# A change to a kernel

A Trainium2 kernel in raw Bass. Each change is traced through the code before it is run; then its result is given, and at the end why.

## The inputs

From the reference program:

~~~python
D_MODEL = 1024
BATCH = 1
SEQ = 2048
DEPTH = 1
DEC_BATCH = 8
DEC_SEQ = 8
PAST_LEN = 4096
PAGE_SIZE = 128
SSM_WIDTH = D_MODEL // 2
SSM_GROUP = 16
N_SSM_GROUPS = SSM_WIDTH // SSM_GROUP
SSM_STATE = 64
ATTN_WIDTH = D_MODEL - SSM_WIDTH
HEAD_DIM = 64
N_HEADS = ATTN_WIDTH // HEAD_DIM
N_KV_HEADS = 2
GQA = N_HEADS // N_KV_HEADS
KV_WIDTH = N_KV_HEADS * HEAD_DIM
IN_WIDTH = SSM_WIDTH + ATTN_WIDTH + 2 * KV_WIDTH
WINDOW = 128
BLOCK = 128
NUM_BUCKETS = 32
MAX_DISTANCE = 128
N_EXPERT_GROUPS = 4
EXPERTS_PER_GROUP = 4
N_EXPERTS = N_EXPERT_GROUPS * EXPERTS_PER_GROUP
TOP_K = 2
D_EXPERT = 256
N_MOD = 6
EPS = 1e-6
NEG_INF = -1e30
kernel_name = "hymba_s5_swa_sink_hmoe_decode_step"
~~~

The reference program's inputs, by name, type and shape:

~~~text
x_prompt: float32 [1, 2048, 1024]
x_sample: float32 [8, 8, 1024]
cache_k: float32 [1, 8, 128, 2, 64]
cache_v: float32 [1, 8, 128, 2, 64]
state_ssm_re: float32 [1, 8, 32, 64]
state_ssm_im: float32 [1, 8, 32, 64]
c_prompt: float32 [1, 1024]
c_sample: float32 [8, 1024]
rel_bias_table: float32 [32, 8]
w_ada: float32 [1, 1024, 6144]
b_ada: float32 [1, 6144]
g_pre_mix: float32 [1, 1024]
g_post_mix: float32 [1, 1024]
g_pre_ffn: float32 [1, 1024]
g_post_ffn: float32 [1, 1024]
w_in: float32 [1, 1024, 1280]
ssm_lam_re: float32 [1, 32, 64]
ssm_lam_im: float32 [1, 32, 64]
ssm_log_dt: float32 [1, 32]
ssm_b_re: float32 [1, 32, 64, 16]
ssm_b_im: float32 [1, 32, 64, 16]
ssm_c_re: float32 [1, 32, 16, 64]
ssm_c_im: float32 [1, 32, 16, 64]
ssm_d: float32 [1, 512]
w_glu: float32 [1, 512, 512]
b_glu: float32 [1, 512]
attn_sinks: float32 [1, 8]
g_ssm_out: float32 [1, 512]
g_attn_out: float32 [1, 512]
w_out: float32 [1, 1024, 1024]
w_group_router: float32 [1, 1024, 4]
b_group_router: float32 [1, 4]
w_expert_router: float32 [1, 1024, 4, 4]
b_expert_router: float32 [1, 4, 4]
w_exp_gate: float32 [1, 16, 1024, 256]
w_exp_up: float32 [1, 16, 1024, 256]
w_exp_down: float32 [1, 16, 256, 1024]
~~~

## The kernel

This version passes the check below. Parts that the changes do not touch are left out, as marked.

~~~python
import math
from contextlib import ExitStack
import numpy as np
import concourse.bass as bass
from concourse import mybir
F32 = mybir.dt.float32
F32R = mybir.dt.float32r
BF16 = mybir.dt.bfloat16
I32 = mybir.dt.int32
U32 = mybir.dt.uint32
ALU = mybir.AluOpType
ACT = mybir.ActivationFunctionType
AX = mybir.AxisListType
P = 128
D = 1024
KD = D // P
SEQ = 2048
DB, DT = 8, 8
NS = DB * DT
NPT = SEQ // P
NT = NPT + 1
TOK = NT * P
SW = 512
AW = 512
KVW = 128
INW = SW + AW + 2 * KVW
# ... lines 27 to 30 left out
WIN = 128
NBUCKET = 32
NH, NKV, GQ = 8, 2, 4
NE, EPG, NEG_ = 16, 4, 4
DE = 256
EPS = 1e-6
MASKED = -1e30
class Semaphores:
    def __init__(self, nc):
        self.nc, self.held = nc, []
    def __enter__(self):
        return self
    def get(self, name):
        self.held.append(self.nc.alloc_semaphore(name=name))
        return self.held[-1]
    def clear(self):
        self.nc.clear_and_free_semaphores(self.held)
# ... lines 48 to 51 left out
class Stage:
    def __init__(self, nc, top, tag):
        self.nc, self.top, self.tag, self.stack = nc, top, tag, ExitStack()
    def __enter__(self):
        return self
    def __exit__(self, *a):
        self.stack.close()
    def sb(self, name, shape, dt=F32):
        return self.stack.enter_context(self.nc.sbuf_tensor(f"{self.tag}_{name}", shape, dt))
    def ps(self, name, shape, dt=F32):
        return self.stack.enter_context(self.nc.psum_tensor(f"{self.tag}_{name}", shape, dt))
    def sem(self, name):
        return self.top.get(f"{self.tag}_{name}")
# ... lines 65 to 72 stand in the diff
        self.wgu, self.wd, self.o = own("wgu", 0, [P, 12 * D]), own("wd", 12, [P, 6 * D]), own("o", 18, [P, 2, D])
    def fence(self, s):
        s.sb("below", [P, (self.at + s.nc.sbuf_base // -32 * 32) // 4])
# ... lines 76 to 81 stand in the diff
        for e in experts:
            for half, name in enumerate(("w_exp_gate", "w_exp_up")):
                view = T[name].rearrange("a e (k p) f -> p (a e) k f", p=P)
                sp.dma_start(slots[:, e, :, half * DE:(half + 1) * DE], view[:, e, :, :]).then_inc(self.first_gu[e], 16)
class Steps:
    def __init__(self, eng, sem):
        self.eng, self.sem, self.base, self.n = eng, sem, 0, 0
# ... lines 89 to 95 left out
def three_products(nc, out, hi, lo, w_hi, w_lo, first, final):
    nc.tensor.matmul(out, hi, w_hi, start=first, stop=False)
    nc.tensor.matmul(out, hi, w_lo, start=False, stop=False)
    return nc.tensor.matmul(out, lo, w_hi, start=False, stop=final)
def mod_row(T, row, r=0, n=P):
    return T["mods"][r, row, :].partition_broadcast(n)
def load_sample_mod(eng, T, dst, row, arrived):
    for b in range(2 * DB):
        eng.dma_start(dst[b * DT:(b + 1) * DT, :], mod_row(T, row, 1 + b % DB, DT)).then_inc(arrived, 16)
# ... lines 105 to 124 left out
def front(nc, T, top, cT):
    with Stage(nc, top, "fr") as s:
# ... lines 127 to 131 left out
        hi, lo = (hl[:, :, n, :].rearrange("p b (k n) -> p b k n", k=KD) for n in range(2))
# ... lines 133 to 135 left out
        E = s.sb("E", [P, 3 * 1024])
        raw = [io[:, 0, :], io[:, 1, :], E[:, 0:INW], E[:, INW:2 * INW]] + [w_bufs[:, n, 0:INW] for n in range(4)]
# ... lines 138 to 149 left out
        ident, junk = s.sb("ident", [P, P]), s.sb("junk", [P, D], BF16)
# ... lines 151 to 167 left out
        (c_loaded, cleared, consts, c_ready, cT_done, cT_ready, mod_mm, mod_done, folded, params, bc_in, flipped) = (
            s.sem(n) for n in ("c_loaded", "cleared", "consts", "c_ready", "cT_done", "cT_ready", "mod_mm", "mod_done", "folded", "params", "bc_in", "flipped"))
# ... lines 170 to 173 left out
        rounded, rest = s.sem("rounded"), s.sem("rest")
        x_in = [s.sem("x_even"), s.sem("x_odd")]
# ... lines 176 to 276 left out
        def _(pool):
# ... lines 278 to 284 left out
            for h in range(2):
                at = 64 + 32 * h
# ... lines 287 to 821 left out
class AttentionBias:
    def __init__(self, s, banks):
        self.tab, self.wide, self.hot = s.sb("tab", [NBUCKET + 1, NH]), s.sb("wide", [NBUCKET + 1, NH, P]), s.sb("hot", [NBUCKET + 1, BW])
        self.rows, self.banks = s.sb("rows", [P, NH, BW]), banks
        self.loaded, self.masked, self.widened, self.done, self.moved = (s.sem(n) for n in ("tab_loaded", "masked", "widened", "bias_done", "bias_moved"))
# ... lines 827 to 849 left out
class AttentionFirst:
    def __init__(self, held):
        sb = held.sb
        self.ident, self.sink, self.bias = sb("ident", [P, P]), sb("sink", [P, NH]), sb("bias", [P, NH, 2 * WIN])
        self.qk = sb("qk", [P, 2, AW + KVW])
        self.arrived, self.kv_stored, self.scan_stored = held.sem("first"), held.sem("kv_stored"), held.sem("scan_stored")
# ... lines 856 to 871 left out
class ScanResults:
    def __init__(self, s, stored):
        sb = s.sb
        self.fin, self.fins, self.mod = sb("fin", [NG, P]), sb("fins", [P, 2, P]), sb("mod", [P, 2, 512])
        self.u, self.us = sb("u", [P, 2, L, SW]), sb("us", [DB, L, SW])
        self.y, self.ys = sb("y", [P, 2, L, SW]), sb("ys", [DB, L, SW])
        self.stored = stored
# ... lines 879 to 899 left out
    def all_stored(self, eng):
        eng.wait_ge(self.stored, 23 * 16)
U5 = 4
def s5(nc, T, top, cT, first, proj_stored):
    with Stage(nc, top, "s5") as s:
        ident, swap = first.ident, s.sb("swap", [P, P])
# ... lines 906 to 911 left out
        A, B = s.sb("A", [P, 2, NCH + DB]), s.sb("B", [P, 2, NCH])
# ... lines 913 to 926 left out
        w_in, mod_mm, mod_done, cleared, consts, folded = (
# ... lines 928 to 940 left out
        def _(sp):
# ... lines 942 to 949 left out
            def load_w(n):
# ... lines 951 to 953 left out
                width = 1024 if half else 2048
# ... lines 955 to 1033 left out
        def _(pe):
# ... lines 1035 to 1053 left out
            def back(g):
# ... lines 1055 to 1057 left out
                nc.tensor.matmul(ps_v[:, 0:NCH + DB], R(q, "T"), uT[:, q, :], start=True, stop=False)
# ... lines 1059 to 1062 left out
                nc.tensor.matmul(ps_v[:, 0:NCH + DB], R(q, "M"), A[:, par, :], start=False, stop=True).then_inc(y_done, 1)
            def unflip(g):
# ... lines 1065 to 1068 left out
                nc.tensor.transpose(ps_y[0:DB, 2 * P:3 * P], yT[:, g % 2, NCH:], ident[:, :]).then_inc(y_flipped, 1)
# ... lines 1070 to 1077 left out
            def modulate(n):
# ... lines 1079 to 1083 left out
                width = 512 if n < KD else 256
# ... lines 1085 to 1103 left out
        def _(pool):
# ... lines 1105 to 1107 left out
            for n, width in enumerate((512, 256)):
                for a in range(4):
                    c = (n + 1) * 2048 + a * width
                    pool.dma_start(mod[32 * a:32 * a + NRW, n, 0:width], T["b_ada"][:, c:c + width].partition_broadcast(NRW)).then_inc(consts, 16)
            for h in range(2):
                pool.dma_start(gains[32 * h:32 * h + NRW, 0, :], T["g_post_mix"][:, h * 512:(h + 1) * 512].partition_broadcast(NRW)).then_inc(consts, 16)
            for a in range(4):
                pool.dma_start(gains[32 * a:32 * a + NRW, 1, 0:256], T["g_pre_ffn"][:, a * 256:(a + 1) * 256].partition_broadcast(NRW)).then_inc(consts, 16)
# ... lines 1116 to 1126 left out
        def _(dve):
# ... lines 1128 to 1133 left out
            def turn(g):
# ... lines 1135 to 1138 left out
                vec.tensor_copy(uT[:, q, :], ps_u[:, :, :].rearrange("p i n -> p (i n)")[:, 0:NCH + DB]).then_inc(uT_ready, 1)
            def scan(g):
# ... lines 1141 to 1150 left out
                vec.tensor_copy(ss[:, :, g:g + 1], ps_s[:, par, NCH:NCH + DB].unsqueeze(2)).then_inc(turned, 1)
# ... lines 1152 to 1160 left out
            def modulation(n):
                dve.wait_ge(mod_mm, (n + 1) * KD)
                dve.wait_ge(consts, 14 * 16)
                width = 256 if n else 512
                vec.tensor_tensor(mod[:, n, 0:width], ps_f[:, 0:width], mod[:, n, 0:width], ALU.add).then_inc(mod_done, 1)
# ... lines 1166 to 1184 left out
NR = NEG_ + NE
RG = 32
class MixingWeights:
    def __init__(self, held, plan):
        sb = held.sb
        self.w_rt, self.b_rt = sb("w_rt", [P, KD, RG]), sb("b_rt", [P, NR])
        self.b_glu, self.g_s, self.g_a = sb("b_glu", [P, SW]), sb("g_s", [P, SW]), sb("g_a", [P, AW])
        self.mod = sb("mod", [P, 2, 3, D])
        at = -(-held.nc.sbuf_base // 32) * 32
        area = sb("area", [P, 2 * (2 + KD), D], F32R)
        plan.place(held.nc, area, at)
        self.hi, self.lo = area[:, 0:2 + KD, :], area[:, 2 + KD:, :]
        self.glu_hi, self.glu_lo = (a[:, 0:2, :].rearrange("p a (b n) -> p (a b) n", b=2) for a in (self.hi, self.lo))
        self.out_hi, self.out_lo = (a[:, 2:, :] for a in (self.hi, self.lo))
# ... lines 1199 to 1204 stand in the diff
            sp.dma_start(dst[:, :], T[name][0, :].partition_broadcast(P)).then_inc(self.rows_in, 16)
        for r in range(3):
# ... lines 1207 to 1211 left out
    def load_raw(self, pool, T, k):
        dst, arrived = self.raw[:, k % 2, :], self.odd if k % 2 else self.even
# ... lines 1214 to 1217 left out
    def split(self, nc, pool, T, first, early):
# ... lines 1219 to 1224 left out
        early.clear()
        for k in range(2 + KD):
            pool.wait_ge(self.odd if k % 2 else self.even, (k // 2 + 1) * 16)
            nc.gpsimd.tensor_copy(self.hi[:, k, :], self.raw[:, k % 2, :]).then_inc(self.rounded, 1)
            pool.wait_ge(self.rounded, k + 1)
            nc.gpsimd.tensor_tensor(self.lo[:, k, :], self.raw[:, k % 2, :], self.hi[:, k, :].bitcast(F32), ALU.subtract).then_inc(self.rest, 1)
            pool.wait_ge(self.rest, k + 1)
            if k < KD:
                self.load_raw(pool, T, k + 2)
        self.load(pool, T)
        pool.wait_ge(self.smods, 3 * 2 * DB * 16)
# ... lines 1236 to 1252 stand in the diff
        mx, nm, ds = s.sb("mx", [P, 2, NH]), s.sb("nm", [P, 2, NH]), s.sb("ds", [P, 2, NH])
        sm, es, rd = s.sb("sm", [P, 2, NH]), s.sb("es", [P, 2, NH]), s.sb("rd", [P, 2, NH])
# ... lines 1255 to 1262 stand in the diff
        (in_even, in_odd, sunk, q_flipped, k_flipped, q_moved, k_moved, summed, o_moved, scored, biased, negated, shifted, exped, es_ready, turned, pt_a, pt_v,
         attended, den, rden, o_out, st_even, st_odd) = (s.sem(n) for n in (
# ... lines 1265 to 1270 stand in the diff
        av = T["attn"].rearrange("(n p) d -> p n d", p=P)
        LASTP = len(ORDER) - 1
        tile_in, tile_out = (in_even, in_odd), (st_even, st_odd)
        blocks_of = lambda t: (1,) if t == 0 else (0, 1)
        @blk.sync
        def _(sp):
            def load(t):
                sp.wait_ge(k_flipped, PLACE[t - 2] + 1)
                sp.dma_start(qk[:, t % 2, :], pv[:, t, 0:AW + KVW]).then_inc(tile_in[t % 2], 16)
            def store(p):
                sp.wait_ge(o_out, p + 1)
                if ORDER[p] == "S":
                    sp.dma_start(T["attn_s"], s_o).then_inc(s_stored, 16)
                else:
                    t = ORDER[p]
                    sp.dma_start(av[:, t, :], o[:, t % 2, :]).then_inc(tile_out[t % 2], 16)
            sp.dma_start(v[:, :, :], pv[:, 0:NPT, AW + KVW:]).then_inc(v_in, 16)
# ... lines 1288 to 1292 left out
            sp.dma_start(s_qkv[0:NS, :], new[:, SW:]).then_inc(s_loaded, 16)
            sp.dma_start(s_vn[:, :, :], new[:, SW + AW + KVW:].rearrange("(b t) c -> t b c", t=DT)).then_inc(s_loaded, 16)
            for kv in range(NKV):
                for g in range(GQ):
                    sp.dma_start(s_bias[g * DT:(g + 1) * DT, kv, :], bias_view(T, DT, kv * GQ + g, KEYS)).then_inc(s_biases, 16)
            load(3)
            sp.dma_start(s_kc[:, :, :], T["cache_k"].rearrange("a b w h d -> w (a b) (h d)")).then_inc(s_loaded, 16)
            sp.dma_start(s_vc[:, :, :], T["cache_v"].rearrange("a b w h d -> w (a b) (h d)")).then_inc(s_loaded, 16)
            sp.wait_ge(s_biases, NH * 16)
            for n in range(1, 4):
                sp.dma_start(s_bias[n * G4:(n + 1) * G4, :, :], s_bias[0:G4, :, :]).then_inc(s_copied, 16)
            for p in range(LASTP + 1):
# ... lines 1305 to 1310 stand in the diff
        @blk.gpsimd
        def _(pool):
            mw.split(nc, pool, T, first, early)
        @blk.scalar
        def _(act):
            A = nc.scalar.activation
            def queries(p):
                act.wait_ge(q_flipped, p + 1)
                if ORDER[p] == "S":
                    A(s_qT[:, :, :, :].rearrange("p b g t -> p g b t"), ps_q[:, 0:GQ * NS].rearrange("p (g b t) -> p g b t", g=GQ, b=DB), ACT.Copy, scale=HD ** -0.5)
                    A(s_kT[:, :, WIN:], ps_q[:, GQ * NS:(GQ + 1) * NS].rearrange("p (b t) -> p b t", b=DB), ACT.Copy)
# ... lines 1322 to 1324 left out
                else:
                    A(qT[:, ORDER[p] % 2, :, :].rearrange("p g n -> p (g n)"), ps_q[:, :], ACT.Copy, scale=HD ** -0.5).then_inc(q_moved, 1)
            def sums(p):
                if ORDER[p] != "S":
                    act.wait_ge(summed, DONE[p])
                    A(oT[:, :], ps_o[:, :], ACT.Copy).then_inc(o_moved, 1)
# ... lines 1331 to 1344 left out
            def probs(p, half):
                act.wait_ge(turned, 2 * p + half + 1)
                if ORDER[p] == "S":
                    n = 2 * half
                    A(s_pn[:, n, :], ps_t[0:DT, 0, P:2 * P], ACT.Copy)
                    A(s_pc[:, n, :], ps_t[:, 0, 0:P], ACT.Copy).then_inc(pt_a, 1)
# ... lines 1351 to 1356 stand in the diff
                exps(0, 0, kv)
            for p in range(LASTP + 1):
                if p:
                    sums(p - 1)
# ... lines 1361 to 1366 stand in the diff
                    exps(p + 1, 0, 0)
                probs(p, 1)
                if p < LASTP:
# ... lines 1370 to 1376 stand in the diff
            vec.tensor_scalar(nsink[:, :], sink[:, :], -1.0, None, ALU.mult).then_inc(sunk, 1)
            def keys(p):
                dve.wait_ge(k_flipped, p + 1)
                if ORDER[p] == "S":
                    vec.tensor_copy(s_kT[:, :, 0:WIN], ps_t[:, :, :].rearrange("p b (c n) -> p (b c) n", c=4)).then_inc(k_moved, 1)
                else:
                    vec.tensor_copy(kT[:, ORDER[p] * P:(ORDER[p] + 1) * P], ps_t[:, 0, 0:P]).then_inc(k_moved, 1)
            def maxima(p, half):
# ... lines 1385 to 1399 left out
                else:
                    k0 = WIN * blocks_of(ORDER[p])[0]
                    for h in HEADS[half]:
                        at = h % 2 * 2 * WIN
# ... lines 1404 to 1423 left out
            def weights(p):
# ... lines 1425 to 1429 left out
            def out(p):
# ... lines 1431 to 1440 left out
                else:
                    t = ORDER[p]
                    if t >= 2:
# ... lines 1444 to 1449 stand in the diff
            maxima(0, 1)
            for p in range(LASTP + 1):
                if p < LASTP:
                    maxima(p + 1, 0)
# ... lines 1454 to 1465 stand in the diff
            def flip_q(p):
                if ORDER[p] != "S":
# ... lines 1468 to 1474 left out
                    for g in range(GQ):
# ... lines 1476 to 1496 left out
            def scores(p, half):
# ... lines 1498 to 1508 left out
                else:
                    t = ORDER[p]
                    k0 = WIN * blocks_of(t)[0]
                    for g in range(2):
                        for kv in range(NKV):
                            rows, h = slice(kv * HD, (kv + 1) * HD), kv * GQ + 2 * half + g
                            at = g * 2 * WIN
# ... lines 1516 to 1518 left out
            def turn(p, half):
# ... lines 1520 to 1529 left out
                else:
                    for n, h in enumerate(HEADS[half]):
                        for k in blocks_of(ORDER[p]):
                            at = (n % 2 * 2 + k) * P
# ... lines 1534 to 1574 left out
            for p in range(LASTP + 1):
# ... lines 1576 to 1578 left out
                if p < LASTP:
                    scores(p + 1, 1)
                if p + 2 <= LASTP:
# ... lines 1582 to 1586 left out
                if p + 2 <= LASTP:
                    flip_k(p + 2)
# ... lines 1589 to 1601 stand in the diff
        hc, hT = s.sb("hc", [P, 2, D]), s.sb("hT", [P, KD, P], F32R)
        tmp, hn, hnT = s.sb("tmp", [P, D]), s.sb("hn", [P, 2, D]), s.sb("hnT", [P, KD, P])
        lT, fold_m = s.sb("lT", [P, P]), s.sb("fold_m", [P, NR])
# ... lines 1605 to 1618 stand in the diff
                self.last = isinstance(i, int) and self.t == LAST
            def sem(self, name):
                return S[f"{name}_{'odd' if self.par else 'even'}"]
        def run(eng, step, pairs=HALF - 1):
            around = lambda i, k: [Tile(i, k + d) if not isinstance(i, int) or 0 <= i * 2 + k + d <= LAST else None for d in (-2, -1, 0, 1, 2)]
# ... lines 1624 to 1631 left out
        yv, av, x2v, hnv = tiles(T["y"]), tiles(T["attn"]), tiles(T["x2"]), tiles(T["hn2"])[:, :, 0:D]
        xp = T["x_prompt"].rearrange("a (n p) d -> p (a n) d", p=P)
        xs = T["x_sample"].rearrange("b t d -> (b t) d")
# ... lines 1635 to 1643 stand in the diff
                        rows = slice(h * NS, (h + 1) * NS)
                        sp.dma_start(y[rows, u.par, :], T["y"][SEQ:SEQ + NS, :]).then_inc(u.sem("in"), 16)
                        sp.dma_start(at[rows, u.par, :], T["attn"][SEQ:SEQ + NS, :]).then_inc(u.sem("in"), 16)
                else:
                    sp.dma_start(y[:, u.par, :].unsqueeze(1), yv[:, bass.ds(u.t, 1), :]).then_inc(u.sem("in"), 16)
                    sp.dma_start(at[:, u.par, :].unsqueeze(1), av[:, bass.ds(u.t, 1), :]).then_inc(u.sem("in"), 16)
# ... lines 1650 to 1662 left out
            def step(before2, before, tile, after, after2):
                if after2:
                    load_ya(after2)
                if before:
                    store(before)
                    clear(before.t)
                    if after:
# ... lines 1670 to 1678 stand in the diff
                old, new = (T[n].rearrange("a b w h d -> (a b) w (h d)") for n in (f"cache_{name}", f"o_{name}_sample"))
                sp.dma_start(new[:, 0:WIN - DT, :], old[:, DT:WIN, :]).then_inc(S["kept"], 16)
            clear(LAST)
            clear(NT)
            sp.dma_start(plan.rc[:, :], T["rconst"]).then_inc(S["kept"], 16)
            sp.dma_start(plan.before[:, :], T["before"]).then_inc(S["kept"], 16)
            for b in range(2):
                for h in range(NH):
                    row, c = SEQ + b * 4 * DT, h * HD
                    src = T["attn_s"].rearrange("(b g t) c -> b g t c", b=4, g=GQ)[:, h % GQ, :, (b * NKV + h // GQ) * HD:(b * NKV + h // GQ + 1) * HD]
                    sp.dma_start(T["attn"][row:row + 4 * DT, c:c + HD].rearrange("(b t) d -> b t d", b=4), src).then_inc(S["spread"], 16)
# ... lines 1690 to 1699 left out
        def _(pool):
            nc.gpsimd.memset(half[:, :], -0.5).then_inc(S["halved"], 1)
            pool.wait_ge(S["halved"], 1)
            def power(u, src, col, n, scales, part, ready):
                pool.wait_ge(S[src], u.t + 1)
                pool.sem_inc(S["passed"], 1)
# ... lines 1706 to 1725 left out
        def _(act):
            A = nc.scalar.activation
            def gelu(u):
                act.wait_ge(u.sem("in"), (HALF + 2) * 32 if u.last else u.q * 32 + 32)
                A(sq[:, :], y[:, u.par, :], ACT.Square).then_inc(S["sq_ready"], 1)
                act.wait_ge(S["w_ready"], u.t + 1)
                A(th1[:, :], gw[:, :], ACT.Tanh).then_inc(S["th1_ready"], 1)
            def square_attn(u):
                A(j4[:, :], at[:, u.par, :], ACT.Square, accum_out=st[:, u.par, 5:6]).then_inc(S["ss5"], 1)
            def glu(u):
                act.wait_ge(S["glu_used"], u.t + 2)
                A(th2[:, :], gv[:, :], ACT.Tanh, scale=0.5).then_inc(S["th2_ready"], 1)
                act.wait_ge(S["o_ready"], u.t + 1)
                A(j3[:, :], o4[:, :], ACT.Square, accum_out=st[:, u.par, 4:5]).then_inc(S["ss34"], 1)
            def square_mix(u):
                act.wait_ge(S["mix_done"], u.t + 1)
                A(j1[:, :], ps_m[:, u.par, :], ACT.Square, accum_out=st[:, u.par, 0:1]).then_inc(S["ss1"], 1)
            def square_x2(u):
                act.wait_ge(S["x2_ready"], u.t + 1)
                A(j2[:, :], x[:, u.par, :], ACT.Square, accum_out=st[:, u.par, 2:3]).then_inc(S["ss2"], 1)
            def move(u, dst, flipped, moved):
                act.wait_ge(S[flipped], u.t + 1)
                A(dst[:, 0:4, :], ps_t[:, 0, :].rearrange("p (k n) -> p k n", k=4), ACT.Copy).then_inc(S[moved], 1)
            def round_z(u):
                act.wait_ge(S["z_flipped"], u.t + 1)
                A(zT[:, :, :], ps_z[:, :].rearrange("p (k n) -> p k n", k=4), ACT.Copy).then_inc(S["z_hi"], 1)
            def parts(u):
                act.wait_ge(S["routed"], u.t + 1)
                A(lT[:, :], ps_g[:, 0:P], ACT.Copy).then_inc(S["part_moved"], 1)
            def round_h(u):
                act.wait_ge(S["h_flipped"], u.t + 1)
                for h in range(2):
                    A(hT[:, 4 * h:4 * h + 4, :], ps_t[:, h, :].rearrange("p (k n) -> p k n", k=4), ACT.Copy).then_inc(S["h_moved_a"], 1)
            def step(before2, before, tile, after, after2):
# ... lines 1760 to 1765 left out
                if after:
                    glu(after)
                else:
                    square_mix(tile)
                if after2:
                    gelu(after2)
                if before:
                    move(before, hnT, "n_flipped", "n_moved_a")
                if after2:
                    round_z(after2)
                if before:
# ... lines 1777 to 1789 stand in the diff
            end = Tile(0, LAST)
            act.wait_ge(S["hn_ready"], NT)
            act.dma_start(hnv[:, LAST:LAST + 1, :], hn[:, end.par, :].unsqueeze(1)).then_inc(end.sem("sth"), 16)
            act.dma_start(x2v[:, LAST:LAST + 1, :], x[:, end.par, :].unsqueeze(1)).then_inc(end.sem("stx"), 16)
            move(Tile(0, LAST), hnT, "n_flipped", "n_moved_a")
            parts(Tile(0, LAST))
        @blk.vector
        def _(dve):
            vec = nc.vector
            def gelu(u):
                dve.wait_ge(S["sq_ready"], u.t + 1)
                vec.tensor_scalar(gq[:, :], sq[:, :], GELU_C * 0.044715, GELU_C, ALU.mult, ALU.add).then_inc(S["g_step"], 1)
                dve.wait_ge(S["g_step"], u.t + 1)
                vec.tensor_tensor(gw[:, :], gq[:, :], y[:, u.par, :], ALU.mult).then_inc(S["w_ready"], 1)
                dve.wait_ge(S["th1_ready"], u.t + 1)
                vec.scalar_tensor_tensor(z2[:, u.par, :], th1[:, :], 1.0, y[:, u.par, :], ALU.add, ALU.mult).then_inc(S["z_ready"], 1)
            def move_z(u):
                dve.wait_ge(S["z_hi"], u.t + 1)
                vec.tensor_tensor(z_lo[:, :, :], ps_z[:, :].rearrange("p (k n) -> p k n", k=4), zT[:, :, :].bitcast(F32), ALU.subtract).then_inc(S["z_moved"], 1)
            def move_h(u):
                for h in range(2):
                    part = slice(4 * h, 4 * h + 4)
                    dve.wait_ge(S["h_moved_a"], u.t * 2 + h + 1)
                    vec.tensor_tensor(h_lo[:, part, :], ps_t[:, h, :].rearrange("p (k n) -> p k n", k=4), hT[:, part, :].bitcast(F32),
                                      ALU.subtract).then_inc(S["h_moved_v"], 1)
            def glu(u):
                dve.wait_ge(S["glu_done"], u.t + 1)
                vec.scalar_tensor_tensor(gv[:, :], ps_g[:, :], 0.5, b_glu[:, :], ALU.mult, ALU.add).then_inc(S["glu_used"], 1)
                dve.wait_ge(S["th2_ready"], u.t + 1)
                vec.scalar_tensor_tensor(o4[:, :], th2[:, :], 1.0, z2[:, u.par, :], ALU.add, ALU.mult).then_inc(S["o_ready"], 1)
            def norms(u):
                dve.wait_ge(S["r34"], u.t + 1)
                vec.scalar_tensor_tensor(hc[:, u.par, 0:SW], o4[:, :], st[:, u.par, 6:7], g_s[:, :], ALU.mult, ALU.mult)
                vec.scalar_tensor_tensor(hc[:, u.par, SW:], at[:, u.par, :], st[:, u.par, 7:8], g_a[:, :], ALU.mult, ALU.mult).then_inc(S["hc_ready"], 1)
            def residual(u):
                kind = 1 if u.last else 0
                dve.wait_ge(S["r1"], u.t + 1)
                vec.scalar_tensor_tensor(tmp[:, :], ps_m[:, u.par, :], st[:, u.par, 1:2], mod[:, kind, 0, :], ALU.mult, ALU.mult).then_inc(S["mix_used"], 1)
                dve.wait_ge(S["mix_used"], u.t + 3)
# ... lines 1829 to 1840 left out
            def logits(u):
                dve.wait_ge(S["folded"], u.t + 1)
                vec.tensor_tensor(lg[:, bass.ds(u.t, 1), :], ps_g[:, P:P + NR].unsqueeze(1), m.b_rt[:, :].unsqueeze(1), ALU.add).then_inc(S["lg_used"], 1)
            def step(before2, before, tile, after, after2):
# ... lines 1845 to 1854 left out
                if after2:
                    gelu(after2)
                if before:
                    move(before, hnT, "n_flipped", "n_moved_v")
                if after2:
# ... lines 1860 to 1873 stand in the diff
                    vec.tensor_tensor(fold_m[:, :], fold_m[:, :], ident[:, g * RG:g * RG + NR], ALU.add).then_inc(S["fold_made"], 1)
# ... lines 1875 to 1881 stand in the diff
            run(dve, step, HALF - 2)
            residual(Tile(0, LAST))
            modulated(Tile(0, LAST))
            logits(Tile(0, LAST - 1))
            move(Tile(0, LAST), hnT, "n_flipped", "n_moved_v")
            logits(Tile(0, LAST))
        @blk.tensor
        def _(pe):
# ... lines 1890 to 1893 left out
            def flip_z(u, first=False):
                pe.wait_ge(S["z_ready"], u.t + 1)
                if not first:
                    pe.wait_ge(S["z_moved"], u.t)
# ... lines 1898 to 1909 stand in the diff
                pe.wait_ge(S["hc_ready"], u.t + 1)
                flip(hc, u, "h_flipped")
            def mix(u, c):
                if c == 0:
                    pe.wait_ge(S["h_moved_v"], u.t * 2 + 2)
                    pe.wait_ge(S["mix_used"], u.t + 1)
                at_ = slice(c * 512, (c + 1) * 512)
                for k in range(KD):
                    last = three_products(nc, ps_m[:, u.par, at_], hT[:, k, :], h_lo[:, k, :], m.out_hi[:, k, at_], m.out_lo[:, k, at_],
# ... lines 1919 to 1926 left out
            def route(u):
                pe.wait_ge(S["n_moved_a"], u.t + 1)
                pe.wait_ge(S["n_moved_v"], u.t + 1)
                pe.wait_ge(S["lg_used"], u.t + 1)
                for k in range(KD):
                    at = k % 4 * RG
                    last = nc.tensor.matmul(ps_g[at:at + RG, 0:P], w_rt[:, k, :], hnT[:, k, :], start=(k < 4), stop=(k >= 4))
                last.then_inc(S["routed"], 1)
            def fold(u, glued=None):
                pe.wait_ge(S["part_moved"], u.t + 1)
                if glued:
                    pe.wait_ge(S["glu_used"], glued.t + 2)
                nc.tensor.matmul(ps_g[:, P:P + NR], lT[:, :], fold_m[:, :], start=True, stop=True).then_inc(S["folded"], 1)
            def step(before2, before, tile, after, after2):
                if after and before:
                    glu(after, before2)
# ... lines 1943 to 1948 left out
                if after2:
                    flip_z(after2)
                if before:
# ... lines 1952 to 1961 stand in the diff
            run(pe, step, HALF - 2)
            flip_n(Tile(0, LAST), False)
            fold(Tile(0, LAST - 1))
            route(Tile(0, LAST))
            fold(Tile(0, LAST))
PAIRS = 2 * (SEQ + NS)
NTILE = (PAIRS + NE * (P - 1)) // P
NSLOT = NTILE * P
NSL = 3
# ... lines 1971 to 1983 left out
def routing_constants():
    q = np.arange(P)
    parts = {"iota": np.tile(np.arange(P), (P, 1)), "tile": np.tile(np.arange(NT), (P, 2)), "order": np.tile([8, 4, 2, 1], (P, 1)),
             "keep": np.tile((np.arange(NT) > 0).astype(int), (P, NE)), "q": q[:, None] + 1, "nowhere": q[:, None] + TOK + 1, "place": np.arange(NTILE) * P + q[:, None], "tau": np.tile(np.arange(NTILE), (P, 1))}
# ... lines 1988 to 1993 left out
def moe(nc, T, top, lg, plan_in):
    E16 = [P, NT, NE]
    with Stage(nc, top, "ex") as s:
        rc, before = plan_in.rc, plan_in.before
# ... lines 1998 to 2004 left out
        A = s.sb("A", E16, BF16)
# ... lines 2006 to 2011 left out
        et, plan = s.sb("et", [1, 3, NTILE]), s.sb("plan", [1, 3, NTILE], I32)
        ident, ones16 = s.sb("ident", [P, P]), s.sb("ones16", [P, NE])
# ... lines 2014 to 2041 left out
        S = {n: s.sem(n) for n in names}
# ... lines 2043 to 2049 left out
        for e in range(NSL):
            S["first_gu", e], S["first_d", e] = plan_in.first_gu[e], s.sem(f"first_d{e}")
# ... lines 2052 to 2059 left out
        sem = lambda name, par: S[f"{name}_{'odd' if par else 'even'}"]
# ... lines 2061 to 2065 left out
        def _(sp):
            row5 = T["w_ada"][0, :, 5 * D:6 * D].rearrange("(k p) n -> p k n", p=P)
            for n in range(NSL):
                sp.sem_inc(S["gu", n], 32)
                sp.sem_inc(S["d", n], 16)
# ... lines 2071 to 2269 left out
        def _(dve):
# ... lines 2271 to 2318 left out
            chain.then(vec.tensor_tensor_scan(sumt[:, :, :].rearrange("p e t -> p (e t)"), C["keep"], counts.rearrange("p e t -> p (e t)"), 0.0, ALU.mult, ALU.add))
# ... lines 2320 to 2378 left out
            def split_d(t, slot):
                dve.wait_ge(S["a_moved"], t + 1)
                vec.scalar_tensor_tensor(a_lo[:, :, :], ps_a[:, 0:2 * P].rearrange("p (k n) -> p k n", k=2), 0.5, a_hi[:, :, :].bitcast(F32), ALU.mult, ALU.subtract).then_inc(S["a_split"], 1)
                for k in range(2):
                    dve.wait_ge(S["d_rounded"], t * 2 + k + 1)
                    vec.tensor_tensor(wd_lo[:, k, :], wd[:, bass.ds(slot * (2 * D) + k * D, D)], wd_hi[:, k, :].bitcast(F32), ALU.subtract).then_inc(S["d_split"], 1)
# ... lines 2385 to 2435 left out
            for t in range(NT):
                if t == LAST:
                    dve.wait_ge(S["G2_samples"], DB * 16)
                finish(t)
        @blk.tensor
        def _(pe):
            pe.sem_inc(S["d_done"], NSL)
# ... lines 2443 to 2463 left out
            def gate_up(t, n):
                pe.wait_ge(S["x_moved_v"], t * 2 + 2)
                pe.wait_ge(S["w_split"], (t + NSL + 1) * PARTS)
                for k in range(KD):
                    at = slice(k * 2 * DE, (k + 1) * 2 * DE)
# ... lines 2469 to 2475 left out
            def down(t):
# ... lines 2477 to 2479 left out
                for c in range(2):
                    at = slice(c * 512, (c + 1) * 512)
# ... lines 2482 to 2518 left out
def hybrid_layer(nc, T):
    for name, (shape, dt) in SCRATCH.items():
        T[name] = nc.dram_tensor(f"scratch_{name}", shape, dt).ap()
    early = Semaphores(nc)
    with Semaphores(nc) as top, Stage(nc, None, "kept") as kept, Stage(nc, top, "route") as route:
        lg = kept.sb("lg", [P, NT, NR])
        with Semaphores(nc) as late, Stage(nc, late, "held") as held:
            cT = held.sb("cT", [P, KD, 32])
            proj_stored = front(nc, T, early, cT)
            first = AttentionFirst(held)
# ... lines 2529 to 2539 stand in the diff
       "ssm_lam_re", "ssm_lam_im", "ssm_log_dt", "ssm_b_re", "ssm_b_im", "ssm_c_re", "ssm_c_im", "ssm_d",
       "w_glu", "b_glu", "attn_sinks", "g_ssm_out", "g_attn_out", "w_out", "w_group_router", "b_group_router",
       "w_expert_router", "b_expert_router", "w_exp_gate", "w_exp_up", "w_exp_down"]
OUTS = [("y_prompt", (1, SEQ, D)), ("y_sample", (DB, DT, D)),
        ("k_prompt", (1, 1, WIN, NKV, HD)), ("v_prompt", (1, 1, WIN, NKV, HD)),
        ("ssm_re_prompt", (1, 1, NG, NST)), ("ssm_im_prompt", (1, 1, NG, NST)),
        ("k_sample", (1, DB, WIN, NKV, HD)), ("v_sample", (1, DB, WIN, NKV, HD)),
        ("ssm_re_sample", (1, DB, NG, NST)), ("ssm_im_sample", (1, DB, NG, NST))]
# ... lines 2548 to 2551 left out
    arrays, T = {}, {}
# ... lines 2553 to 2555 left out
        T[name] = nc.dram_tensor(f"in_{name}_dram", a.shape, mybir.dt.from_np(a.dtype), kind="ExternalInput").ap()
# ... lines 2557 to 2561 left out
~~~

## The check

Each version is built for the chip and then run in the instruction-level simulator with its race detector on. The run must end, and the outputs must be finite and agree with the reference within bounds. A version can fail by a data race, a semaphore race, a deadlock, NaN or inf, wrong values, a read of memory that it has not written, or a refusal by the build. The simulator fills memory that was never written with NaN and refuses most reads of bytes that still belong to an earlier tile. The race detector takes semaphore waits and drains, with what follows from them, as order. Queue order serves between TensorE's matmuls and transposes, except in the row-tile case below; on another engine it does not order a compute instruction's write after an earlier compute instruction's read, whatever the distance. It also counts as data races, when nothing orders them, two engines on one PSUM bank and 32-partition quadrant, reads included; two matmuls from different row tiles of one tiling mode into one bank and quadrant; and two Pool instructions in which different Q7 cores both read or both write the same 16 partitions, the cores being counted from each operand's start partition. A wait on an engine's compute instruction covers its earlier compute instructions. Most reads of SBUF or PSUM bytes last written under another tensor's name are refused, padding included.

## Change 1, to the kernel above

~~~diff
--- before.py
+++ after.py
@@ -65,8 +65,6 @@
     def block(self):
         return self.stack.enter_context(self.nc.Block())
 class Routing:
-    def __init__(self, s):
-        self.first_gu = [s.sem(f"first_gu{e}") for e in range(NSL)]
     def place(self, nc, area, at):
         self.area, self.at = area, at
         own = lambda name, a, shape: nc.alloc_sbuf_tensor_at(f"route_{name}", shape, F32, offset=at + a * D * 4)
@@ -76,6 +74,7 @@
         s.sb("area", [P, 2 * (2 + KD), D])
         assert s.nc.sbuf_base == self.at + 2 * (2 + KD) * D * 4
     def constants(self, s):
+        self.first_gu = [s.sem(f"first_gu{e}") for e in range(NSL)]
         self.rc, self.before = (s.stack.enter_context(s.nc.sbuf_tensor(f"route_{n}", [P, w], F32, side="right")) for n, w in (("rc", RCW), ("before", P)))
     def load_first(self, sp, T, experts):
         slots = self.wgu[:, :].rearrange("p (s k f) -> p s k f", s=NSL, k=KD)
@@ -1199,6 +1198,9 @@
         self.raw = None
         self.even, self.odd, self.rounded, self.rest, self.rows_in, self.smods, self.padded = (
             held.sem(n) for n in ("even", "odd", "rounded", "rest", "rows_in", "smods", "padded"))
+    def keep(self, held):
+        sb = held.sb
+        self.y, self.at, self.z2 = sb("y", [P, 2, SW]), sb("at", [P, 2, AW]), sb("z2", [P, 2, SW])
     def load(self, sp, T):
         by_row = lambda a: a.rearrange("a (k p) n -> p (a k) n", p=P)
         for dst, name in ((self.b_glu, "b_glu"), (self.g_s, "g_ssm_out"), (self.g_a, "g_attn_out")):
@@ -1236,17 +1238,26 @@
         pool.wait_ge(self.rows_in, 10 * 16)
         pool.wait_ge(self.padded, 1)
 S_AT = 6
+PRE_LOAD = 11
 ORDER = list(range(S_AT)) + ["S"] + list(range(S_AT, NPT))
 PLACE = {item: p for p, item in enumerate(ORDER)}
 DONE = {p: sum(item != "S" for item in ORDER[:p + 1]) for p in range(len(ORDER))}
 HEADS = [[kv * GQ + 2 * half + g for kv in range(NKV) for g in range(2)] for half in range(2)]
-def attention(nc, T, top, mw, first, early):
+class Staging:
+    def __init__(self, s):
+        sb = s.sb
+        self.raw, self.qkv = sb("raw", [P, 2, D]), sb("s_qkv", [P, AW + 2 * KVW])
+        self.kc, self.vc, self.vn = sb("s_kc", [P, DB, KVW]), sb("s_vc", [P, DB, KVW]), sb("s_vn", [DT, DB, KVW])
+        self.kT = sb("s_kT", [P, DB, WIN + DT])
+        self.width = 2 * D + AW + 2 * KVW + 3 * DB * KVW + DB * (WIN + DT)
+def attention(nc, T, top, mw, first, early, staging):
     NB = 2 * NKV
     KEYS = WIN + DT
     G4 = GQ * DT
     with Stage(nc, top, "at") as s:
         ident, bias, sink, qk = first.ident, first.bias, first.sink, first.qk
-        mw.raw = s.sb("raw", [P, 2, D])
+        mw.raw = staging.raw
+        s.sb("passing", [P, staging.width - 3 * 2 * SW])
         nsink, v = s.sb("nsink", [P, NH]), s.sb("v", [P, NPT, KVW])
         qT, kT = s.sb("qT", [P, 2, GQ, P]), s.sb("kT", [P, SEQ])
         sc, pT = s.sb("sc", [P, 2, NH, 2 * WIN]), s.sb("pT", [P, 2, NH, P])
@@ -1255,8 +1266,8 @@
         o, oT = s.sb("o", [P, 2, AW]), s.sb("oT", [P, AW])
         s_bias, s_hsel, s_sink_c = s.sb("s_bias", [P, NKV, KEYS]), s.sb("s_hsel", [NH, NKV, P]), s.sb("s_sink_c", [NH, 1])
         s_sink, s_nsink = s.sb("s_sink", [P, NB]), s.sb("s_nsink", [P, NB])
-        s_qkv, s_kc, s_vc, s_vn = s.sb("s_qkv", [P, AW + 2 * KVW]), s.sb("s_kc", [P, DB, KVW]), s.sb("s_vc", [P, DB, KVW]), s.sb("s_vn", [DT, DB, KVW])
-        s_qT, s_kT = first.spare[:, :, :].rearrange("p b (g t) -> p b g t", g=GQ), s.sb("s_kT", [P, DB, KEYS])
+        s_qkv, s_kc, s_vc, s_vn = staging.qkv, staging.kc, staging.vc, staging.vn
+        s_qT, s_kT = first.spare[:, :, :].rearrange("p b (g t) -> p b g t", g=GQ), staging.kT
         s_sc, s_pc, s_pn = s_qkv[:, 0:NB * KEYS].rearrange("p (n k) -> p n k", n=NB), s_kc[:, 0:NB, :], s_kc[0:DT, NB:, :]
         s_o = s_kT[:, :, :].rearrange("p b k -> p (b k)")[:, 0:NB * HD]
         ps_s, ps_q, ps_t, ps_o = s.ps("ps_s", [P, 4, 512]), s.ps("ps_q", [P, 512]), s.ps("ps_t", [P, 2, 512]), s.ps("ps_o", [P, 512])
@@ -1265,6 +1276,9 @@
              "in_even", "in_odd", "sunk", "q_flipped", "k_flipped", "q_moved", "k_moved", "summed", "o_moved", "scored", "biased", "negated", "shifted", "exped", "es_ready", "turned",
              "pt_a", "pt_v", "attended", "den", "rden", "o_out", "st_even", "st_odd"))
         v_in, s_loaded, s_biases, s_copied, s_stored = (s.sem(n) for n in ("v_in", "s_loaded", "s_biases", "s_copied", "s_stored"))
+        pre_in, pre_act, pre_dve = (s.sem(n) for n in ("pre_in", "pre_act", "pre_dve"))
+        (SQUARED, SQUARED_1, TANHED, TANHED_1) = (1, 2, 3, 4)
+        (SCALED, INNER, SCALED_1, INNER_1) = (1, 2, 3, 4)
         mw.attn_stored = st_odd
         blk = s.block()
         pv = T["proj"][:, SW:].rearrange("(n p) d -> p n d", p=P)
@@ -1305,6 +1319,15 @@
                 if ORDER[p] != "S" and ORDER[p] + 4 < NPT:
                     load(ORDER[p] + 4)
                 store(p)
+                if p == PRE_LOAD:
+                    sp.wait_ge(mw.rest, 2 + KD)
+                    sp.wait_ge(s_stored, 16)
+                    first.results.all_stored(sp)
+                    for t in range(2):
+                        sp.wait_ge(tile_out[t], 16)
+                    for t in range(2):
+                        sp.dma_start(mw.y[:, t, :], T["y"][t * P:(t + 1) * P, :]).then_inc(pre_in, 16)
+                        sp.dma_start(mw.at[:, t, :], T["attn"][t * P:(t + 1) * P, :]).then_inc(pre_in, 16)
             for t in range(2):
                 sp.wait_ge(tile_out[t], (NPT // 2 - t) * 16)
             sp.wait_ge(s_stored, 16)
@@ -1351,6 +1374,12 @@
                 else:
                     b0, h = blocks_of(ORDER[p])[0], HEADS[half][0]
                     A(pT[:, b0:, h:h + 2, :], ps_t[:, 0, :].rearrange("p (h k n) -> p k h n", h=2, k=2)[:, b0:, :, :], ACT.Copy).then_inc(pt_a, 1)
+            def pre_square(t):
+                act.wait_ge(pre_in, 4 * 16)
+                A(mw.z2[:, t, :], mw.y[:, t, :], ACT.Square).then_inc(pre_act, 1)
+            def pre_tanh(t):
+                act.wait_ge(pre_dve, INNER_1 if t else INNER)
+                A(mw.z2[:, t, :], mw.z2[:, t, :], ACT.Tanh).then_inc(pre_act, 1)
             queries(0)
             queries(1)
             for kv in range(NKV):
@@ -1361,6 +1390,8 @@
                 exps(p, 1, 0)
                 probs(p, 0)
                 exps(p, 1, 1)
+                if p == LASTP:
+                    pre_square(0)
                 if p + 2 <= LASTP and p + 2 != S_AT:
                     queries(p + 2)
                 if p < LASTP:
@@ -1370,7 +1401,10 @@
                     exps(p + 1, 0, 1)
                 if p + 2 == S_AT:
                     queries(S_AT)
+            pre_square(1)
+            pre_tanh(0)
             sums(LASTP)
+            pre_tanh(1)
         @blk.vector
         def _(dve):
             vec = nc.vector
@@ -1444,6 +1478,12 @@
                         dve.wait_ge(tile_out[t % 2], t // 2 * 16)
                     vec.tensor_tensor(o[:, t % 2, :].rearrange("p (k g d) -> p k g d", k=NKV, g=GQ), ps_o[:, :].rearrange("p (g k d) -> p k g d", g=GQ, k=NKV),
                                       rd[:, p % 2, :].rearrange("p (k g) -> p k g", k=NKV).unsqueeze(3).broadcast_to([P, NKV, GQ, HD]), ALU.mult).then_inc(o_out, 1)
+            def pre_scale(t):
+                dve.wait_ge(pre_act, SQUARED_1 if t else SQUARED)
+                vec.tensor_scalar(mw.z2[:, t, :], mw.z2[:, t, :], GELU_C * 0.044715, GELU_C, ALU.mult, ALU.add).then_inc(pre_dve, 1)
+            def pre_inner(t):
+                dve.wait_ge(pre_dve, SCALED_1 if t else SCALED)
+                vec.tensor_tensor(mw.z2[:, t, :], mw.z2[:, t, :], mw.y[:, t, :], ALU.mult).then_inc(pre_dve, 1)
             keys(0)
             maxima(0, 0)
             keys(1)
@@ -1454,12 +1494,19 @@
                 probs(p, 0)
                 if p:
                     out(p - 1)
+                if p == LASTP:
+                    pre_scale(0)
                 probs(p, 1)
                 if p + 2 <= LASTP:
                     keys(p + 2)
                 weights(p)
                 if p < LASTP:
                     maxima(p + 1, 1)
+            pre_inner(0)
+            pre_scale(1)
+            pre_inner(1)
+            dve.wait_ge(pre_act, TANHED)
+            vec.scalar_tensor_tensor(mw.z2[:, 0, :], mw.z2[:, 0, :], 1.0, mw.y[:, 0, :], ALU.add, ALU.mult)
             out(LASTP)
         @blk.tensor
         def _(pe):
@@ -1589,13 +1636,12 @@
                 attend(p, 1)
             back(LASTP)
 GELU_C = 2.0 * math.sqrt(2.0 / math.pi) / 2.0
-def mixing(nc, T, top, m, lg, plan):
+def mixing(nc, T, top, m, lg, plan, ident):
     with Stage(nc, top, "mx") as s:
-        ident = s.sb("ident", [P, P])
         w_rt, b_glu, g_s, g_a, mod = m.w_rt, m.b_glu, m.g_s, m.g_a, m.mod
-        y, at, x = s.sb("y", [P, 2, SW]), s.sb("at", [P, 2, AW]), s.sb("x", [P, 2, D])
+        y, at, x = m.y, m.at, s.sb("x", [P, 2, D])
         sq, gq, gw, th1 = s.sb("sq", [P, SW]), s.sb("gq", [P, SW]), s.sb("gw", [P, SW]), s.sb("th1", [P, SW])
-        z2, zT = s.sb("z2", [P, 2, SW]), s.sb("zT", [P, 4, P], F32R)
+        z2, zT = m.z2, s.sb("zT", [P, 4, P], F32R)
         z_lo, h_lo = s.sb("z_lo", [P, 4, P], F32R), s.sb("h_lo", [P, KD, P], F32R)
         gv, th2, o4 = s.sb("gv", [P, SW]), s.sb("th2", [P, SW]), s.sb("o4", [P, SW])
         j1, j2, j3, j4 = s.sb("j1", [P, D], BF16), s.sb("j2", [P, D], BF16), s.sb("j3", [P, SW], BF16), s.sb("j4", [P, AW], BF16)
@@ -1605,14 +1651,13 @@
         st = s.sb("st", [P, 2, 12])
         half = s.sb("half", [P, 2])
         ps_t, ps_g, ps_m, ps_z = s.ps("ps_t", [P, 2, 512]), s.ps("ps_g", [P, 512]), s.ps("ps_m", [P, 2, D]), s.ps("ps_z", [P, 512])
-        names = ("in_even in_odd x_even x_odd stx_even stx_odd sth_even sth_odd consts sq_ready g_step w_ready th1_ready "
+        names = ("in_even in_odd x_even x_odd stx_even stx_odd sth_even sth_odd sq_ready g_step w_ready th1_ready "
                  "z_ready z_flipped z_hi z_moved glu_done glu_used th2_ready o_ready ss5 ss34 p3 r34 hc_ready hc_part h_flipped h_moved_a h_moved_v mix_done "
                  "ss1 p1 r1 mix_used x2_ready ss2 p2 r2 hn_part hn_ready n_flipped n_moved_a n_moved_v routed part_moved folded lg_used passed zeroed halved scaled fold_made kept spread").split()
         S = {n: s.sem(n) for n in names}
         blk = s.block()
         HALF = NPT // 2
         LAST = NT - 1
-        NCONST = 1
         class Tile:
             def __init__(self, i, k):
                 self.t, self.par, self.q = i * 2 + k, k % 2, i + k // 2
@@ -1635,9 +1680,8 @@
         accv, zeros = tiles(T["acc"]), T["zeros"].unsqueeze(1)
         @blk.sync
         def _(sp):
-            def load_ya(u, first=False):
-                if not first:
-                    sp.wait_ge(S["hc_ready"], u.t - 1)
+            def load_ya(u):
+                sp.wait_ge(S["hc_ready"], u.t - 1)
                 if u.last:
                     sp.wait_ge(S["spread"], 2 * NH * 16)
                     for h in range(2):
@@ -1670,9 +1714,8 @@
                         load_x(after)
             for n in ("stx_even", "stx_odd", "sth_even", "sth_odd"):
                 sp.sem_inc(S[n], 16)
-            load_ya(Tile(0, 0), True)
-            load_ya(Tile(0, 1), True)
-            sp.dma_start(ident[:, :], T["ident"]).then_inc(S["consts"], 16)
+            for n in ("in_even", "in_odd"):
+                sp.sem_inc(S[n], 32)
             load_x(Tile(0, 0))
             load_x(Tile(0, 1))
             for name in ("k", "v"):
@@ -1777,13 +1820,13 @@
                     parts(before)
                 if after:
                     round_h(after)
-            gelu(Tile(0, 0))
-            round_z(Tile(0, 0))
+            for n in ("sq_ready", "th1_ready"):
+                act.sem_inc(S[n], 2)
             act.wait_ge(m.attn_stored, NPT // 2 * 16)
             square_attn(Tile(0, 0))
-            gelu(Tile(0, 1))
+            round_z(Tile(0, 0))
+            round_z(Tile(0, 1))
             glu(Tile(0, 0))
-            round_z(Tile(0, 1))
             round_h(Tile(0, 0))
             run(act, step, HALF - 2)
             square_x2(Tile(0, LAST))
@@ -1860,14 +1903,13 @@
                     move_z(after2)
                 if after:
                     move_h(after)
-            for n, k in (("glu_used", 1), ("mix_used", 2), ("lg_used", 1)):
+            for n, k in (("z_ready", 1), ("glu_used", 1), ("mix_used", 2), ("lg_used", 1), ("g_step", 2), ("w_ready", 2)):
                 dve.sem_inc(S[n], k)
             first = Tile(0, 0)
-            gelu(first)
+            vec.scalar_tensor_tensor(z2[:, 1, :], z2[:, 1, :], 1.0, y[:, 1, :], ALU.add, ALU.mult).then_inc(S["z_ready"], 1)
             vec.tensor_scalar(g_s[:, :], g_s[:, :], 0.25, None, ALU.mult).then_inc(S["scaled"], 1)
             move_z(first)
-            gelu(Tile(0, 1))
-            dve.wait_ge(S["consts"], NCONST * 16)
+            move_z(Tile(0, 1))
             for g in range(4):
                 if g:
                     dve.wait_ge(S["fold_made"], g)
@@ -1875,7 +1917,6 @@
                 else:
                     vec.tensor_copy(fold_m[:, :], ident[:, 0:NR]).then_inc(S["fold_made"], 1)
             glu(first)
-            move_z(Tile(0, 1))
             dve.wait_ge(S["scaled"], 1)
             norms(first)
             move_h(first)
@@ -1898,12 +1939,14 @@
                 for k in range(4):
                     last = nc.tensor.transpose(ps_z[:, k * P:(k + 1) * P], z2[:, u.par, k * P:(k + 1) * P], ident[:, :])
                 last.then_inc(S["z_flipped"], 1)
-            def glu(u, routed=None):
+            def glu(u, routed=None, meanwhile=None):
                 pe.wait_ge(S["z_moved"], u.t + 1)
                 pe.wait_ge(S["glu_used"], u.t + 1)
                 if routed:
                     pe.wait_ge(S["part_moved"], routed.t + 1)
                 for k in range(4):
+                    if meanwhile and k == 1:
+                        flip_z(meanwhile)
                     last = three_products(nc, ps_g[:, :], zT[:, k, :], z_lo[:, k, :], m.glu_hi[:, k, :], m.glu_lo[:, k, :], k == 0, k == 3)
                 last.then_inc(S["glu_done"], 1)
             def flip_h(u):
@@ -1952,10 +1995,8 @@
                     route(before)
                 if after:
                     flip_h(after)
-            pe.wait_ge(S["consts"], NCONST * 16)
             flip_z(Tile(0, 0), True)
-            glu(Tile(0, 0))
-            flip_z(Tile(0, 1))
+            glu(Tile(0, 0), None, Tile(0, 1))
             glu(Tile(0, 1))
             flip_h(Tile(0, 0))
             pe.wait_ge(S["fold_made"], 4)
@@ -2529,11 +2570,14 @@
             first.spare = cT
             s5(nc, T, early, cT, first, proj_stored)
             with Stage(nc, late, "mw") as weights:
-                plan = Routing(route)
+                plan = Routing()
                 mw = MixingWeights(weights, plan)
-                attention(nc, T, late, mw, first, early)
+                with Stage(nc, late, "aw") as passing:
+                    staging = Staging(passing)
+                mw.keep(weights)
+                attention(nc, T, late, mw, first, early, staging)
                 plan.constants(route)
-                mixing(nc, T, late, mw, lg, plan)
+                mixing(nc, T, late, mw, lg, plan, first.ident)
         moe(nc, T, top, lg, plan)
 INS = ["x_prompt", "x_sample", "cache_k", "cache_v", "state_ssm_re", "state_ssm_im", "c_prompt", "c_sample",
        "rel_bias_table", "w_ada", "b_ada", "g_pre_mix", "g_post_mix", "g_pre_ffn", "g_post_ffn", "w_in",
~~~

### Trace

1. Hunks in order.
 - `Routing`: `first_gu` (3 semaphores) moves from the constructor to `constants`.
 - `MixingWeights.keep`: new `y`, `at`, `z2`, each [P, 2, 512].
 - `Staging`: `raw`, `s_qkv`, `s_kc`, `s_vc`, `s_vn`, `s_kT` allocated in a stage that closes; `attention` uses them, with a filler `passing`.
 - Attention: `pre_in`, `pre_act`, `pre_dve`; SP preloads tiles 0 and 1 at p = 11; ACT and DVE compute most of their gelu.
 - Mixing: `ident` comes from `first.ident`; `consts` removed; semaphore credits replace the first loads and gelus.
 - ACT prologue: `round_z(0)`, `round_z(1)`, then `glu(0)`. DVE: `move_z` for both tiles early. PE: `flip_z(Tile(0, 1))` runs inside `glu(Tile(0, 0))` at k = 1.
 - `hybrid_layer`: new wiring.

2. Layout. Staging floats per partition: 2048 + 768 + 3·1024 + 8·136 = 6976, equal to `staging.width`. `keep` takes 3072 of them and `passing` 3904, so later attention tensors stay clear. `y` lies on `raw[:, 0]` and `at` on `raw[:, 1]`; `z2` covers `s_qkv` (768) and the first 256 floats of `s_kc`. Mixing loses its own three buffers and an ident, so the net growth is none. The three new semaphores in attention replace three that are now taken after `early.clear()`.

3. Could the preload overwrite live staging data? SP waits `mw.rest` ≥ 10, which follows the last Pool read of `raw`, and `s_stored` ≥ 16, which follows the whole sample computation at p = 6: the scores in `s_qkv`, the probabilities in `s_kc`, and the output. ACT writes `z2` only after `pre_in` ≥ 64, which follows both. Every byte of `y`, `at` and `z2` is written under its new name before it is read. Ordered.

4. Is the `tile_out[t]` ≥ 16 wait ambiguous among several stores? At p = 11 the tile is 10. DVE had already waited for `t // 2 * 16` = 80 on the even semaphore before that output, and SP saw its `o_out`. On the odd side tile 9's output waited for 64. Stores of one parity therefore do not overlap, and the first 16 comes from tile 0 or 1. `all_stored` supplies the order for `T["y"]`; `first.results` is assigned in lines left out.

5. Gelu counts. ACT's `pre_act` goes square 0 → 1, square 1 → 2, tanh 0 → 3, tanh 1 → 4. DVE's `pre_dve` goes scale 0 → 1, inner 0 → 2, scale 1 → 3, inner 1 → 4. The waits use 1, 2 and 3 on `pre_act`, and 1 to 4 on `pre_dve`, each matching its producer. No cycle appears: `pre_scale(0)` needs ACT past `exps(p, 1, 1)`, whose maxima DVE issued one trip earlier; `out(LASTP)` needs `sums(LASTP)`, which follows `pre_tanh(0)`, which needs only `INNER`.

6. The value `TANHED_1` is never waited on, yet mixing's DVE reads `z2[:, 1, :]`. Does the block boundary order it? The unchanged code already has the last `logits` write `lg` with no visible waiter in that block, and the next stage reads `lg`. A draining boundary is likely, although the Block code is not printed. Tile 0's final DVE write is followed by `out(LASTP)`, whose `o_out` SP waits for.

7. Mixing credits. `in_even` and `in_odd` start at 32; tile 2 waits for 64, and the last tile for (8 + 2)·32 = 320 = 8·32 + 4·16. `sq_ready`, `th1_ready`, `g_step` and `w_ready` start at 2 and tile 2 waits for 3. `z_ready` gets 1 by credit and 2 from the new DVE instruction. `load_ya` of tile 2 still waits for `hc_ready` ≥ 1. These agree.

8. Now the prologue across engines. The buffer is single: `zT` is `[P, 4, P]` with no parity axis, and so is `z_lo`. PE runs `flip_z(Tile(0, 0), True)`, and `z_flipped` becomes 1. ACT `round_z(0)` fills `zT`; DVE `move_z(first)` fills `z_lo`, and `z_moved` becomes 1. PE `glu(Tile(0, 0), None, Tile(0, 1))` then passes its waits and issues three products on `zT[:, 0]` and `z_lo[:, 0]`.

9. At k = 1, `if meanwhile and k == 1: flip_z(meanwhile)` runs. It waits for `z_ready` ≥ 2 and `z_moved` ≥ 1, both met without any later product, then transposes `z2[:, 1]` into `ps_z`. The last transpose raises `z_flipped` to 2. Only after that does PE issue products k = 1, 2, 3, nine matmuls reading `zT[:, 1:4]` and `z_lo[:, 1:4]` for tile 0.

10. Does anything keep ACT from refilling `zT` meanwhile? `round_z(u)` contains only `act.wait_ge(S["z_flipped"], u.t + 1)`, here ≥ 2, and then `A(zT[:, :, :], ps_z...)`, which writes all four slices. Just before it on ACT is `round_z(0)`; `glu(Tile(0, 0))`, whose `glu_used` ≥ 2 wait follows the products, now comes after it. Nothing in that sequence waits for `glu_done`.

11. The wait on the transpose covers PE's earlier instructions, hence k = 0 alone. Products k = 1 to 3 are later on PE, so the ACT write and those PE reads are unordered. The Trainium skill's overview says that engines run in parallel and meet only through semaphores. The old prologue called `flip_z(Tile(0, 1))` after all of `glu(Tile(0, 0))`, so the same semaphore then covered every product.

12. `z_lo` follows suit: `move_z(Tile(0, 1))` waits only for `z_hi` ≥ 2 and rewrites all of `z_lo`, and the DVE wait on `glu_done` comes later, in `glu(first)`. The PSUM side is safe: the transposes go to `ps_z`, while the open accumulation is in `ps_g`, a separate tensor.

13. Ranking. The unordered overwrite of `zT` by ACT, and of `z_lo` by DVE, while PE still owes nine products of tile 0 exists on every schedule. Values of tile 1 could enter tile 0's products, so wrong numbers could follow, but the race detector should report the unordered accesses first. The preload, the counts and the layout close. The forecast is a data race in mixing's prologue.

Verdict before the run: it fails with a data race (chance of passing: 4 in 100).

### Result

The version failed with a data race.

~~~text
RaceCondition: Single-core race (core 0)
WRITE(mx_zT) without proper synchronization with prior op READ(mx_zT) which is PE instruction #2574, but this WRITE is only synchronized with PE instructions through #2572.
Prior Instruction I-8588 :  PE Matmult out=[dt.float32@mx_ps_g_set:[[512, 128], [1, 512]]] in=[dt.float32r@mw_area_set+10752:[[20480, 128], [1, 512]], dt.float32r@mx_zT_set+128:[[512, 128], [1, 128]]] start_tensor_calc=False stop_tensor_calc=False tile_size=(128, 128) tile_position=(0, 0) 
Current Instruction I-8107 : ACT Activation wait:S[mx_z_flipped]>=2 out=[dt.float32r@mx_zT_set:[[512, 128], [1, 512]]] in=[dt.float32@mx_ps_z_set:[[512, 128], [1, 512]], 0, 1, 0] func=ActivationFunctionType.Copy  update:S[mx_z_hi]++1
~~~

## Trying a fix

Steps 9 to 12 found it: ACT I-8107 has only `mx_z_flipped` >= 2, PE #2572, while I-8588, #2574, reads `mx_zT` at +128, slice k = 1. ACT must wait for `glu_done` >= 1; `z_hi` then orders `move_z` on `z_lo` too, and the interleaved transposes stay.

~~~diff
--- before.py
+++ after.py
@@ -1826,4 +1826,5 @@
             square_attn(Tile(0, 0))
             round_z(Tile(0, 0))
+            act.wait_ge(S["glu_done"], 1)
             round_z(Tile(0, 1))
             glu(Tile(0, 0))
~~~

`glu_done` reaches 1 with the last product of tile 0, so both refills follow every read. No cycle: those products need `z_moved` >= 1, the initial `glu_used` and `z_ready` >= 2, none of which needs the second `round_z`. The next `glu_done` increment needs `z_moved` >= 2, hence follows the new wait. No space or count changes. The remaining risk is a later fault, in the credits or in values, which the race hid. Chance of passing: 86 in 100.

The patched version passed the check.

The pass confirms the cure: the new wait closes the `zT` race and, through `z_hi`, the unreported one on `z_lo`. With single copies it adds no order beyond need. It gives up the overlap of tile 1's `round_z` and `move_z` with tile 0's products; the interleaved transposes stay. No other printed `glu` call passes `meanwhile`. The preload and credits passed only together with the rest, and the patched version was not run on a chip.

## Why change 1 failed

The deciding rule comes from the check: a wait on an engine's compute instruction covers that instruction and its earlier compute instructions, not that engine's later ones. Before the change, `flip_z(Tile(0, 1))` came after all of `glu(Tile(0, 0))`, and on ACT `glu(Tile(0, 0))` came before the second `round_z`. A chip is exposed too: the Trainium skill's overview calls unsynchronised access by parallel engines a real hazard.

The trace in hindsight. The forecast was right, by the real cause; steps 8 to 12 decided it and hold.

Step 7 is false where it says `z_ready` gets "2 from the new DVE instruction"; `.then_inc(S["z_ready"], 1)` adds 1, bringing it to 2. The numbers 6976, 3904, 80 and 320 recount correctly.

The pass in the simulator bears out the preload, counts and layout together, though no run tested them alone. Step 4 leaned on left-out lines for `first.results`, step 6 on the unprinted Block.

To carry over. When a signalling instruction is moved ahead of other work on its engine, list the buffer reads and writes that now come after it. Then check whether the waiter on that signal, or what follows the waiter, overwrites bytes they still read, or reads or overwrites bytes they write, with no other wait that orders the two.
